# A change to a kernel

A Trainium2 kernel in Tile for eight cores. Each change is traced through the code before it is run; then its result is given, and at the end why.

## The inputs

From the reference program:

~~~python
D_MODEL = 1024
BATCH = 1
SEQ = 512
DEPTH = 2
CHUNK = 64
N_MIXERS = 2
N_A_LAYERS = (DEPTH + 1) // 2
N_B_LAYERS = DEPTH // 2
EPS = 1e-6
NEG_INF = -1e30
GMLP_CHUNK = 128
GMLP_FFN = 6 * D_MODEL
GMLP_HALF = GMLP_FFN // 2
GMLP_GROUPS = 8
GMLP_GROUP_WIDTH = GMLP_HALF // GMLP_GROUPS
HEAD_DIM = 64
N_Q_HEADS = D_MODEL // HEAD_DIM
N_KV_HEADS = 4
Q_PER_KV = N_Q_HEADS // N_KV_HEADS
Q_WIDTH = N_Q_HEADS * HEAD_DIM
KV_WIDTH = N_KV_HEADS * HEAD_DIM
WINDOW = 128
WINDOW_CHUNKS = WINDOW // CHUNK
ROPE_THETA = 10000.0
PEER_HEADS = 8
PEER_KEYS = 128
PEER_EXPERTS = PEER_KEYS * PEER_KEYS
PEER_QUERY_DIM = 256
PEER_HALF = PEER_QUERY_DIM // 2
PEER_TOPK = 16
PEER_TOKEN_BLOCK = 128
kernel_name = "hybrid_gmlp_swa_sink_peer_stream"
_drawn_inputs = setup_float32
def setup_float32(seed: int = 0) -> dict:
    key = jax.random.key(0)
    ks = jax.random.split(key, 24)
    f32 = jnp.float32
    nrm = lambda k, shape, scale: jax.random.normal(k, shape, f32) * scale
    return {
        "x": nrm(ks[0], (BATCH, SEQ, D_MODEL), 1.0),
        "mix_norm_g": 1.0 + nrm(ks[1], (DEPTH, D_MODEL), 0.01),
        "ffn_norm_g": 1.0 + nrm(ks[2], (DEPTH, D_MODEL), 0.01),
        "gmlp_w_in": nrm(ks[3], (N_A_LAYERS, D_MODEL, GMLP_FFN), D_MODEL ** -0.5),
        "gmlp_b_in": nrm(ks[4], (N_A_LAYERS, GMLP_FFN), 0.01),
        "gmlp_ln_g": 1.0 + nrm(ks[5], (N_A_LAYERS, GMLP_HALF), 0.01),
        "gmlp_ln_b": nrm(ks[6], (N_A_LAYERS, GMLP_HALF), 0.01),
        "gmlp_w_s": nrm(ks[7], (N_A_LAYERS, GMLP_GROUPS, GMLP_CHUNK, GMLP_CHUNK), 0.5 * GMLP_CHUNK ** -0.5),
        "gmlp_b_s": 1.0 + nrm(ks[8], (N_A_LAYERS, GMLP_GROUPS, GMLP_CHUNK), 0.1),
        "gmlp_w_out": nrm(ks[9], (N_A_LAYERS, GMLP_HALF, D_MODEL), GMLP_HALF ** -0.5),
        "gmlp_b_out": nrm(ks[10], (N_A_LAYERS, D_MODEL), 0.01),
        "attn_w_qkv": nrm(ks[11], (N_B_LAYERS, D_MODEL, Q_WIDTH + 2 * KV_WIDTH), D_MODEL ** -0.5),
        "attn_b_qkv": nrm(ks[12], (N_B_LAYERS, Q_WIDTH + 2 * KV_WIDTH), 0.01),
        "attn_q_gain": 1.0 + nrm(ks[13], (N_B_LAYERS, HEAD_DIM), 0.01),
        "attn_k_gain": 1.0 + nrm(ks[14], (N_B_LAYERS, HEAD_DIM), 0.01),
        "attn_sinks": nrm(ks[15], (N_B_LAYERS, N_Q_HEADS), 0.5),
        "attn_w_o": nrm(ks[16], (N_B_LAYERS, Q_WIDTH, D_MODEL), Q_WIDTH ** -0.5),
        "attn_b_o": nrm(ks[17], (N_B_LAYERS, D_MODEL), 0.01),
        "peer_w_query": nrm(ks[18], (DEPTH, D_MODEL, PEER_HEADS * PEER_QUERY_DIM), D_MODEL ** -0.5),
        "peer_keys_1": nrm(ks[19], (DEPTH, PEER_KEYS, PEER_HALF), PEER_HALF ** -0.5),
        "peer_keys_2": nrm(ks[20], (DEPTH, PEER_KEYS, PEER_HALF), PEER_HALF ** -0.5),
        "peer_expert_u": nrm(ks[21], (DEPTH, PEER_EXPERTS, D_MODEL), D_MODEL ** -0.5),
        "peer_expert_v": nrm(ks[22], (DEPTH, PEER_EXPERTS, D_MODEL), PEER_HEADS ** -0.5),
    }
def setup_float32(seed=0):
    import zlib
    import numpy as np
    out = dict(_drawn_inputs(seed))
    spreads = {}
    factors = {'gmlp_ln_g': 4.025,
     'gmlp_ln_b': 4.073,
     'attn_b_qkv': 3.53,
     'attn_q_gain': 8.0,
     'attn_k_gain': 8.0,
     'attn_sinks': 8.0,
     'attn_b_o': 3.815}
    for name, (base, spread) in spreads.items():
        noise = np.random.default_rng([zlib.crc32(name.encode()), seed]).standard_normal(out[name].shape)
        drawn = base * np.exp(spread * noise) if base else spread * noise
        out[name] = __import__('jax').numpy.asarray(drawn.astype(out[name].dtype))
    for name, factor in factors.items():
        out[name] = (out[name] * factor).astype(out[name].dtype)
    return out
def setup_inputs():
    return {k: jnp.asarray(v).astype(jnp.bfloat16) for k, v in setup_float32(0).items()}
~~~

## The kernel

This version passes the check below. Parts that the changes do not touch are left out, as marked.

~~~python
import numpy as np
import concourse.bass as bass
from concourse import mybir
ALU = mybir.AluOpType
ACT = mybir.ActivationFunctionType
AX = mybir.AxisListType
F32 = mybir.dt.float32
BF = mybir.dt.bfloat16
F16 = mybir.dt.float16
I32 = mybir.dt.int32
GROUPS = [list(range(8))]
EIGHT = ("core_a", "core_b", "hbm")
# ... lines 13 to 22 left out
def _rope_tables():
    pos = np.arange(512, dtype=np.float64)
    inv = 1.0 / (10000.0 ** (np.arange(0, 64, 2, dtype=np.float64) / 64))
    ang = pos[:, None] * inv[None, :]
    c, s = np.cos(ang), np.sin(ang)
    return np.concatenate([c, c, -s, s], axis=1).astype(np.float32)
CANDS = [(a, b) for a in range(16) for b in range(16) if (a + 1) * (b + 1) <= 16]
def kernel(tc, ins, outs, dbg=None):
# ... lines 31 to 37 stand in the diff
    mask_d = nc.inline_tensor(mask_np, name="mask_tab")
# ... lines 39 to 45 stand in the diff
        _n = [0]
        ET = mybir.EngineType
        ms = tc.manual_schedule(engines={ET.PE, ET.SP, ET.Activation, ET.DVE})
        ms.__enter__()
        def ct(shape, dt, name):
            return cp.tile(shape, dt, name=name)
        KB = 1024
        OFF = dict(WQ=0, UT=32 * KB, V=64 * KB, G=96 * KB, A=128 * KB, X=144 * KB, H=152 * KB, Y=160 * KB)
        def bt(shape, dt, name, region, off=0):
            return bp.tile(shape, dt, name=name, offset=OFF[region] + off)
        def mm(name="mm"):
            _n[0] += 1
            return pp.tile([128, 512], F32, name=f"{name}{_n[0]}", tag="mm", bufs=6)
        def trp():
            _n[0] += 1
            return pp.tile([128, 1024], BF, name=f"tr{_n[0]}", tag="tr", bufs=2)
        V, S, G, T = nc.vector, nc.scalar, nc.gpsimd, nc.tensor
        SP, AQ = nc.sync, nc.scalar
        x_in = ins["x"][0]
        w_in = ins["gmlp_w_in"][0].rearrange("(k p) c -> p k c", p=128)
# ... lines 66 to 84 stand in the diff
        G.dma_start(out=vec[16:32, :], in_=vrow(ins["ffn_norm_g"]))
        G.dma_start(out=vec[32:40, :], in_=vrow(ins["gmlp_b_out"]))
# ... lines 87 to 93 stand in the diff
        xo = bt([64, K], BF, "xo", "UT", 30 * KB)
        SP.dma_start(out=xo[:], in_=x_in[bass.ds(pid * 64, 64), :])
        wsr = ct([128, 128], BF, "wsr")
        SP.dma_start(out=wsr[:], in_=ins["gmlp_w_s"][0, 0])
        bsB = ct([128, 128], BF, "bsB")
        SP.dma_start(out=bsB[:], in_=ins["gmlp_b_s"][0].to_broadcast([128, 128]))
        codeB = ct([128, 64], I32, "codeB")
        SP.dma_start(out=codeB[:], in_=code_d[:, :].to_broadcast([128, 64]))
        wout = bt([128, 3, K], BF, "wout", "G", 24 * KB)
        SP.dma_start(out=wout[:], in_=ins["gmlp_w_out"][0].rearrange("(k p) d -> p k d", p=128))
        ur_at = [
            [("X", 0), ("X", 4)] + [("G", 4 * i) for i in range(6)],
            [("X", 0), ("X", 4)] + [("UT", 16 + 4 * i) for i in range(4)] + [("X", 0), ("X", 4)],
        ]
        ud = [ins["peer_expert_u"][l].rearrange("(a p) d -> p a d", p=128) for l in range(2)]
        vd = [ins["peer_expert_v"][l].rearrange("(a p) d -> p a d", p=128) for l in range(2)]
        wqd = [ins["peer_w_query"][l].rearrange("(k p) c -> p k c", p=128) for l in range(2)]
        ur, wq, kraw, Vt = {}, {}, {}, {}
        def load_u(l, i):
            reg, o = ur_at[l][i]
            ur[l, i] = bt([128, 2, K], BF, f"ur{l}_{i}", reg, o * KB)
            SP.dma_start(out=ur[l, i][:], in_=ud[l][:, i * 2 : i * 2 + 2, :])
        def load_wq(l):
            wq[l] = bt([128, 8, 2048], BF, f"wq{l}", "WQ")
            for i in range(4):
                SP.dma_start(out=wq[l][:, i * 2 : i * 2 + 2, :], in_=wqd[l][:, i * 2 : i * 2 + 2, :])
            kraw[l] = ct([128, 2, 128], BF, f"kraw{l}")
            SP.dma_start(out=kraw[l][:, 0, :], in_=ins["peer_keys_1"][l])
            SP.dma_start(out=kraw[l][:, 1, :], in_=ins["peer_keys_2"][l])
        hold = ct([1, 8], BF, "hold")
        nhold = [0]
        def hold_on(ap):
            SP.dma_start(out=hold[0:1, nhold[0] : nhold[0] + 1], in_=ap)
            nhold[0] += 1
        def load_v(l, after):
            hold_on(after)
            Vt[l] = [bt([128, 4, K], BF, f"V{l}_{i}", "V", i * 8 * KB) for i in range(4)]
            for q4 in range(4):
                for i in range(2):
                    SP.dma_start(
                        out=Vt[l][q4][:, i * 2 : i * 2 + 2, :], in_=vd[l][:, q4 * 4 + i * 2 : q4 * 4 + i * 2 + 2, :]
# ... lines 135 to 146 stand in the diff
        V.memset(mhalf[:], -0.5)
        def rstd_act(out, in_, n):
            p = out.shape[0]
# ... lines 150 to 158 stand in the diff
        hg = [bt([128, 8, 128], F32, f"hg{i}", "UT", (8 + 4 * i) * KB) for i in range(2)]
        ss0 = ct([128, 4], F32, "ss0")
        junk = bt([128, K], BF, "junk", "A", 12 * KB)
        v = bt([128, 4, 384], F32, "v", "A", 0)
        st = ct([128, 2, 4], F32, "st")
        jf = [ct([128, 384], F32, f"jf{i}") for i in range(2)]
        def prep_x(tt):
            tp = trp()
            for dt in range(8):
# ... lines 168 to 173 stand in the diff
                V.tensor_tensor(
                    out=f[:, h], in0=tv3[:, h], in1=mixg[0][:, h].unsqueeze(2).to_broadcast([128, 4, 128]), op=ALU.mult
                )
                S.copy(xh[:, h, cs], f[:, h])
            for h in hs_:
                V.tensor_tensor(out=xl[:, h, cs], in0=f[:, h], in1=xh[:, h, cs], op=ALU.subtract)
            S.activation(junk[:], xs[:, tt, :], ACT.Square, accum_out=ss0[:, tt : tt + 1])
# ... lines 181 to 192 stand in the diff
                out=f[:], in0=vps[tt][:, 0:384], scalar=rs0[:, tt : tt + 1], in1=bvB[:], op0=ALU.mult, op1=ALU.add
            )
            S.activation(v[:, tt, :], f[:], ACT.Gelu_apprx_tanh, accum_out=st[:, 0, tt : tt + 1])
            S.activation(f[:], v[:, tt, :], ACT.Square, accum_out=st[:, 1, tt : tt + 1])
        prep_x(0)
# ... lines 198 to 202 left out
        rsB = bt([128, 512], F32, "rsB", "G", 30 * KB)
        mm_v(2)
        tp = trp()
        T.transpose(tp[:, 0:128], vec[:], ident[:])
        vecT = ct([128, 64], F32, "vecT")
        V.tensor_copy(vecT[:], tp[:, 0:64])
# ... lines 209 to 211 left out
        tp = trp()
        T.transpose(tp[:, 0:128], wsr[:], ident[:])
        wsT = ct([128, 128], BF, "wsT")
        V.tensor_copy(wsT[:], tp[:, 0:128])
        V.memset(wsT[64:128, 0:64], 0.0)
        xT_ = [ct([128, 8, 64], F32, f"xT{i}") for i in range(2)]
        xoT = xT_[1]
        tp = trp()
        for dt in range(8):
            T.transpose(tp[:, dt * 64 : (dt + 1) * 64], xo[:, dt * 128 : (dt + 1) * 128], ident[0:64, 0:64])
        V.tensor_tensor(
            out=xoT[:], in0=tp[:, 0:512].rearrange("p (k t) -> p k t", k=8),
            in1=bout.unsqueeze(2).to_broadcast([128, 8, 64]), op=ALU.add,
        )
        mm_v(3)
# ... lines 227 to 242 stand in the diff
            V.scalar_tensor_tensor(
                out=tcs[:, c3, :], in0=rwp[:, 0:128], scalar=lnb[:, c3 : c3 + 1], in1=bsB[:], op0=ALU.mult, op1=ALU.add
            )
        u = bt([128, 3, 512], F32, "u", "UT", 24 * KB)
# ... lines 247 to 253 left out
        yh = bt([128, 3, 4, 8, 16], BF, "yh", "H", 0)
        yl = bt([128, 3, 4, 8, 16], BF, "yl", "H", 3 * KB)
        ym = [bt([128, 512], F32, f"ym{i}", "A", (12 + 2 * i) * KB) for i in range(2)]
        ym.append(bt([128, 512], F32, "ym2", "A", 0))
        with tc.collective(replica_groups=GROUPS, shared_outs=[stR[:]], sems=1) as cc:
            (sm,) = cc.sems
            cc.remote_dma_broadcast_einops(
                stR[:], st[:].rearrange("p a b -> p (a b)"), remote_sem=sm, repeat="R p f -> S p R f"
            )
            cc.wait_inc(sm, 16, acquire=[stR[:]])
# ... lines 264 to 266 left out
        def mm_u(c3, dts):
            if c3 not in ups:
# ... lines 269 to 301 left out
        V.tensor_reduce(out=sp[:], in_=stR[:].rearrange("p r k -> p k r"), axis=AX.X, op=ALU.add)
        V.tensor_scalar(out=mu[:], in0=sp[:, 0:4], scalar1=1.0 / 3072, scalar2=None, op0=ALU.mult)
        V.tensor_tensor(out=m2[:], in0=mu[:], in1=mu[:], op=ALU.mult)
        V.scalar_tensor_tensor(out=var[:], in0=sp[:, 4:8], scalar=1.0 / 3072, in1=m2[:], op0=ALU.mult, op1=ALU.subtract)
        V.tensor_scalar(out=var[:], in0=var[:], scalar1=0.0, scalar2=1e-6, op0=ALU.max, op1=ALU.add)
        G.tensor_tensor(out=var[:], in0=var[:], in1=mhalf[:], op=ALU.pow)
# ... lines 308 to 358 left out
        def flip_pe(l, h, tag="tr"):
            i, a = h // 2, h % 2
            q = i // 2
            if (l, q) not in UT:
                UT[l, q] = bt([128, 4, 8, 128], BF, f"UT{l}_{q}", "UT", q * 8 * KB)
            tp = trp()[:] if tag == "tr" else mm("f")[:].bitcast(BF)
            for dt in range(8):
                T.transpose(tp[:, dt * 128 : (dt + 1) * 128], ur[l, i][:, a, dt * 128 : (dt + 1) * 128], ident[:])
            dst = UT[l, q][:, (i % 2) * 2 + a].rearrange("p k e -> p (k e)")
            return lambda eng: S.copy(dst, tp) if eng == "S" else V.tensor_copy(dst, tp)
        def flip(l, h, eng, tag="tr"):
            flip_pe(l, h, tag)(eng)
        keyT = [ct([128, 2, 128], BF, f"keyT{l}") for l in range(2)]
        def flip_keys(l):
            tp = trp()
            for i in range(2):
                T.transpose(tp[:, i * 128 : (i + 1) * 128], kraw[l][:, i, :], ident[:])
            V.tensor_copy(keyT[l][:].rearrange("p a n -> p (a n)"), tp[:, 0:256])
        def send_piece(cc, k, send, recv, nh_):
            pat = "R (S p) h d -> S (R p) h d" if nh_ == 2 else "R (S p) d -> S (R p) d"
            cc.remote_dma_broadcast_einops(recv[:], send[:], remote_sem=cc.sems[k], rearrange=pat)
            cc.wait_inc(cc.sems[k], 16, acquire=[recv[:]])
        def sum_pieces(recvs, js, nh_, xout, xin, dts=range(8)):
            acc = mm("acc")
            d0, n, m = dts[0], len(dts), len(js) * 16
            for q, recv in enumerate(recvs):
                for k in range(n):
                    o = acc[:, k * m + q * 16 : k * m + q * 16 + 16]
                    for i in range(nh_):
                        src = recv[:, i, k * 128 : (k + 1) * 128] if nh_ == 2 else recv[:, k * 128 : (k + 1) * 128]
                        T.matmul(o, lhsT=src, rhs=sel[:], start=(i == 0), stop=(i == nh_ - 1))
            ts = slice(js[0] * 16, js[0] * 16 + m)
            V.tensor_tensor(
# ... lines 392 to 426 stand in the diff
            xg = ct([128, 8, 64], F32, "xg")
            sq = ct([128, 8, 64], BF, "sq")
            rsb = ct([128, 64], F32, "rsb")
            hb = ct([128, 8, 64], F16, "hb")
            hl = ct([128, 8, 64], F16, "hl")
            class Norm:
                def __init__(self, xt, gain, ts, out, lo=None):
                    self.xt, self.gain, self.ts, self.out, self.lo = xt, gain, ts, out, lo
                    self.n = ts.stop - ts.start
                    self.p = None
                def square(self, dts=slice(0, 8)):
                    ts, k = self.ts, dts.stop - dts.start
                    S.activation(sq[:, dts, ts], self.xt[:, dts, ts], ACT.Square)
                    V.tensor_tensor(
                        out=xg[:, dts, ts], in0=self.xt[:, dts, ts],
                        in1=self.gain[:, dts].unsqueeze(2).to_broadcast([128, k, self.n]), op=ALU.mult,
                    )
                def total(self, dts=slice(0, 8)):
                    if self.p is None:
                        self.p = mm("ss")
                    for dt in range(dts.start, dts.stop):
                        T.matmul(self.p[:, 0 : self.n], lhsT=onesb[:], rhs=sq[:, dt, self.ts], start=(dt == 0), stop=(dt == 7))
                def scale(self, apply=True):
                    rstd_act(rsb[:, self.ts], self.p[:, 0 : self.n], 1024)
                    self.rb = rsb[:, self.ts].unsqueeze(1).to_broadcast([128, 8, self.n])
# ... lines 452 to 458 stand in the diff
                    V.tensor_tensor(out=self.lo[:, :, ts], in0=xg[:, :, ts], in1=self.out[:, :, ts], op=ALU.subtract)
            tA, tB = slice(0, 48), slice(48, 64)
            nA = Norm(xT_[0], ffng[0], tA, hb, hl)
            nB = Norm(xT_[0], ffng[0], tB, hb, hl)
            f1 = flip_pe(0, 1, "mm")
            f0("V")
            nA.square()
            f1("S")
            nA.total()
            f2 = flip_pe(0, 2)
# ... lines 469 to 475 stand in the diff
        nB.total()
        f5 = flip_pe(0, 5, "mm")
        nB.scale()
        f3("S")
        f4("V")
        fl = [(f5, "S"), (flip_pe(0, 6), "V"), (flip_pe(0, 7, "mm"), "S")]
        if dbg: nc.gpsimd.dma_start(out=dbg["x1"][:, :], in_=xT_[0][:].rearrange("p k t -> p (k t)"))
        tv = ct([128, 8, 16], F32, "tv")
        ti = ct([128, 8, 16], I32, "ti")
# ... lines 485 to 487 left out
        tci = ct([128, 2, 64], I32, "tci")
# ... lines 489 to 494 left out
        G.memset(cand[:], -3.0e38)
        NC = len(CANDS)
        def peer(l, after_send, s_fill, o_hook, finish, fr=()):
            split = l == 0
            qh = bt([128, 16, 64], F16, f"qh{l}", "G", 0)
            ql = bt([128, 16, 64], F16, f"ql{l}", "G", 2 * KB) if split else None
            sc = bt([128, 8, 128], F32, f"sc{l}", "G", 4 * KB)
# ... lines 502 to 505 left out
            with tc.collective(replica_groups=GROUPS, shared_outs=[hT[:]], sems=1) as cc:
                cc.remote_dma_broadcast_einops(
                    hT[:].rearrange("p r k t -> p r (k t)"), hb[:].rearrange("p k t -> p (k t)"),
                    remote_sem=cc.sems[0], repeat="R p f -> S p R f",
                )
                cc.wait_inc(cc.sems[0], 16, acquire=[hT[:]])
# ... lines 512 to 640 left out
            def one_hot(j, hb_):
                tb = j * 2 + hb_
                ts = slice(tb * 8, tb * 8 + 8)
# ... lines 644 to 661 left out
            def send_gate(cc, k, j):
                cc.remote_dma_broadcast_einops(
                    Gr[j][:].rearrange("p r t a -> p r (t a)"), Gs[j][:].rearrange("p s t a -> p s (t a)"),
                    remote_sem=cc.sems[k], rearrange="R p S f -> S p R f",
                )
                cc.wait_inc(cc.sems[k], 16, acquire=[Gr[j][:]])
# ... lines 668 to 673 left out
            with tc.collective(replica_groups=GROUPS, shared_outs=[t[:] for t in Gr[0:2]], sems=2) as cc:
# ... lines 675 to 697 left out
            with tc.collective(replica_groups=GROUPS, shared_outs=[t[:] for t in outs_], sems=8 + len(fr)) as cc:
# ... lines 699 to 718 left out
                for n, (j, cs, i) in enumerate(parts):
                    p = mm("O")
                    w = cs.stop - cs.start
                    for a in range(16):
# ... lines 723 to 726 left out
                        if i == 5 and a == 4:
                            finish(cc, 3, orecv[3])
                            o_hook(5)
                    dst = osend[i][:, cs] if j < 3 else osend[i][:]
                    (V.tensor_copy if n % 2 else S.copy)(dst, p[:, 0:w])
                    if j == 3 or cs.start:
                        send_piece(cc, i, osend[i], orecv[i], 1)
                    if cs.start == 0:
                        mids[j]()
                        o_hook(j)
                finish(cc, 4, orecv[4])
                o_hook(4)
                finish(cc, 5, orecv[5])
        wqkv = [bt([128, 5, 1536], BF, "wqkv0", "G", 0), bt([128, 3, 1536], BF, "wqkv1", "Y", 0)]
        wo = bt([128, 8, K], BF, "wo", "G", 16 * KB)
# ... lines 742 to 748 left out
        snk = ct([128, 16], BF, "snk")
        sinkB = ct([128, 2, 2, 2], F32, "sinkB")
        msink = ct([128, 8], F32, "msink")
        h16 = ct([128, 8, 64], F16, "h16")
# ... lines 753 to 759 stand in the diff
                G.memset(bq[:], 0.0)
                SP.dma_start(out=bq[0:1, :], in_=ins["attn_b_qkv"][:, :])
                for i in range(2):
                    SP.dma_start(out=rope[i * 64 : i * 64 + 64, :], in_=rope_d[bass.ds(pid * 64, 64), :])
                SP.dma_start(out=mcolB[:], in_=mask_d[bass.ds(pid, 1), 0:1].to_broadcast([128, 1]))
                SP.dma_start(out=gq[:, 0, :], in_=ins["attn_q_gain"][:, :].to_broadcast([128, 64]))
                SP.dma_start(out=gq[:, 1, :], in_=ins["attn_k_gain"][:, :].to_broadcast([128, 64]))
                SP.dma_start(out=snk[:], in_=ins["attn_sinks"][:, :].to_broadcast([128, 16]))
                SP.dma_start(out=wqkv[1][:], in_=wd[:, 5:8, :])
                for i in range(2, 6):
                    load_u(1, i)
            if k == 1:
                load_u(1, 0)
                load_u(1, 1)
                SP.dma_start(out=wqkv[0][:, 0:3, :], in_=wd[:, 0:3, :])
                SP.dma_start(out=wqkv[0][:, 3:5, :], in_=wd[:, 3:5, :])
                flip_keys(1)
            if k == 2:
                for g2 in range(2):
                    V.tensor_copy(
# ... lines 780 to 785 stand in the diff
                for i in range(2):
                    V.tensor_tensor(out=rt[:, i, 0, :], in0=rope[:, 0:64], in1=gq[:, i, :], op=ALU.mult)
                    V.tensor_tensor(out=rt[:, i, 1, 0:32], in0=rope[:, 64:96], in1=gq[:, i, 32:64], op=ALU.mult)
                    V.tensor_tensor(out=rt[:, i, 1, 32:64], in0=rope[:, 96:128], in1=gq[:, i, 0:32], op=ALU.mult)
                V.tensor_scalar(out=rtq[:], in0=rt[:, 0], scalar1=0.125, scalar2=None, op0=ALU.mult)
            if k == 3:
                aA.square()
            if k == 5:
                aA.total()
                aA.scale()
            if k == 4:
                for h in range(3):
                    fa.append(flip_pe(1, h, "mm"))
                fa[0]("V")
                fa[1]("S")
        def finish0(cc, i, recv):
            j, dts = [(0, range(8)), (1, range(8)), (2, range(8)), (3, range(4)), (3, range(4, 6)), (3, range(6, 8))][i]
            sum_pieces([recv], [j], 1, xT_[1], xT_[0], dts)
# ... lines 804 to 822 left out
        G.tensor_tensor(out=xb[:], in0=xT_[1][:], in1=bo.unsqueeze(2).to_broadcast([128, 8, 64]), op=ALU.add)
# ... lines 824 to 826 left out
        def proj(out, dt, c0, w):
            if dt < 8:
                T.matmul(out, lhsT=h16[:, dt, :], rhs=w_at(dt)[:, c0 : c0 + w], start=(dt == 0), stop=False)
            else:
                T.matmul(out, lhsT=first[:, 0:64], rhs=bq[:, c0 : c0 + w], start=False, stop=True)
# ... lines 832 to 837 left out
        kk = ct([128, 256], F16, "kk")
        vv = ct([128, 256], F16, "vv")
        kvr = [bt([64, 8, 256], F16, f"kvr{i}", "A", i * 4 * KB) for i in range(2)]
        wk = bt([128, 256], F32, "wk", "A", 8 * KB)
        wk2 = bt([128, 256], F32, "wk2", "A", 9 * KB)
# ... lines 843 to 845 left out
        wsk = bt([128, 256], F32, "wsk", "H", 2 * KB)
        q16 = bt([128, 512], F16, "q16", "H", 0)
        qf16 = bt([128, 512], F16, "qf16", "H", 1 * KB)
        hss = [ct([128, 8], F32, f"hss{i}") for i in range(2)]
        h3 = lambda ap: ap.rearrange("p (h d) -> p h d", d=64)
        def rope_sin(out, src, tab, pr, n):
            for lo, hi in ((0, 32), (32, 0)):
                V.tensor_tensor(
                    out=h3(out)[:, :, lo : lo + 32], in0=h3(src)[:, :, hi : hi + 32],
                    in1=tab[pr, lo : lo + 32].unsqueeze(1).to_broadcast([pr.stop - pr.start, n, 32]), op=ALU.mult,
                )
# ... lines 857 to 863 stand in the diff
                cc.wait_inc(cc.sems[i], 16, acquire=[kvr[i][:]])
            S.activation(wsk[pk, :], pk_[pk, 0:256], ACT.Square)
            rope_sin(wk2[pk, :], pk_[pk, 0:256], rt[:, 1, 1, :], pk, 4)
            S.copy(vv[0:64, :], pv_[0:64, 0:256])
            V.tensor_reduce(out=hk, in_=h3(wsk[pk, :]), axis=AX.X, op=ALU.add)
            rstd_act(hk, hk, 64)
# ... lines 870 to 877 stand in the diff
            send_kv(1, vv[0:64, :])
        hold_on(kvr[1][0:1, 7, 255:256].bitcast(BF))
        wd = ins["attn_w_o"][0].rearrange("(k p) d -> p k d", p=128)
        for i in range(4):
            SP.dma_start(out=wo[:, i * 2 : i * 2 + 2, :], in_=wd[:, i * 2 : i * 2 + 2, :])
        S.activation(wsq[:], pq[:], ACT.Square)
        S.copy(q16[:], pq[:])
        V.tensor_reduce(out=hss[0][:], in_=h3(wsq[:]), axis=AX.X, op=ALU.add)
        rstd_act(hss[0][:], hss[0][:], 64)
        rope_sin(wq2[:], q16[:], rtq[:, 1, :], aq, 8)
        V.tensor_tensor(out=h3(wq1[:]), in0=h3(q16[:]), in1=rtq[:, 0, :].unsqueeze(1).to_broadcast([128, 8, 64]), op=ALU.mult)
        V.tensor_tensor(out=wq1[:], in0=wq1[:], in1=wq2[:], op=ALU.add)
        kg = lambda ap: ap.rearrange("p (k g d) -> p k g d", k=2, g=4)
        V.tensor_tensor(
            out=qf16[:].rearrange("p (g k d) -> p k g d", g=4, k=2), in0=kg(wq1[:]),
            in1=hss[0][:].rearrange("p (k g) -> p k g", k=2).unsqueeze(3).to_broadcast([128, 2, 4, 64]), op=ALU.mult,
        )
# ... lines 895 to 902 stand in the diff
            for hg in range(2):
                T.transpose(tk16[:, hg * 64 : hg * 64 + 64], kk[ps_, hg * 128 : (hg + 1) * 128], ident16[ps_, ps_])
            V.tensor_copy(kT[:, :, c0 : c0 + 64], tk16[:, 0:128].rearrange("p (g t) -> p g t", g=2))
        qT = bt([128, 2, 4, 64], F16, "qT", "A", 14336)
        tq16 = trp()[:].bitcast(F16)
        flip_k(1, 0, mm("tk")[:].bitcast(F16))
# ... lines 909 to 918 stand in the diff
                    rows = slice(kv2 * 64, kv2 * 64 + 64)
                    g = hg * 2 + gp
                    T.matmul(
                        sps[kv2][:, g * 128 : (g + 1) * 128], lhsT=qT[rows, hg, gp * 2 : gp * 2 + 2, :].rearrange("p g t -> p (g t)"),
                        rhs=kT[rows, hg, :], start=False, stop=True, skip_group_check=True,
                    )
        nmx = ct([128, 8], F32, "nmx")
        se = ct([128, 8], F32, "se")
        den = ct([128, 8], F32, "den")
        pe = bt([128, 8, 128], F16, "pe", "H", 2 * KB)
        pn = bt([128, 8, 128], F16, "pn", "H", 4 * KB)
# ... lines 930 to 937 stand in the diff
            for g in range(b * 4, b * 4 + 4):
                S.activation(
# ... lines 940 to 947 stand in the diff
        def soft_scale(b):
            V.tensor_tensor(out=den[:, bs[b]], in0=den[:, bs[b]], in1=se[:, bs[b]], op=ALU.add)
            V.reciprocal(den[:, bs[b]], den[:, bs[b]])
            for g in range(b * 4, b * 4 + 4):
                V.tensor_scalar(out=pn[:, g, :], in0=pe[:, g, :], scalar1=den[:, g : g + 1], scalar2=None, op0=ALU.mult)
        op = mm("op")
        oT = bt([128, 8, 64], F16, "oT", "A", 13 * KB)
        xps = [mm("xp0"), mm("xp1")]
        kts = lambda kv2: [hg * 4 + kv2 * 2 + gp for hg in range(2) for gp in range(2)]
        tpps = {}
        def flip_p(b):
            tpp16 = tpps[b] = trp()[:].bitcast(F16)
            for g in range(4):
                T.transpose(tpp16[:, g * 128 : (g + 1) * 128], pn[:, b * 4 + g, :], ident16[:])
        def copy_p(b, cp):
            cp(pT[:, bs[b], :].rearrange("p g t -> p (g t)"), tpps[b][:, 0:512])
        def attend(b):
            for hg in range(2):
                for gp in range(2):
                    g = b * 4 + hg * 2 + gp
                    kt = hg * 4 + b * 2 + gp
                    c0 = (hg * 2 + b) * 64
                    for g2 in range(2):
                        T.matmul(
                            op[g2 * 64 : g2 * 64 + 64, kt * 64 : kt * 64 + 64], lhsT=vv[:, c0 : c0 + 64],
                            rhs=pT[:, g, g2 * 64 : g2 * 64 + 64], start=True, stop=True,
                        )
        def copy_o(b):
            o5 = oT[:].rearrange("p (h k g) t -> p h k g t", h=2, k=2)[:, :, b]
            S.copy(o5, op[:].rearrange("p (h k g t) -> p h k g t", h=2, k=2, g=2)[:, :, b])
        def out_proj(b, h):
            for dt in range(4):
                for i, kt in enumerate(kts(b)):
                    c0 = (h * 4 + dt) * 128
                    T.matmul(
                        xps[h][:, dt * 64 : (dt + 1) * 64], lhsT=wo[:, kt, c0 : c0 + 128], rhs=oT[:, kt, :],
# ... lines 984 to 1004 stand in the diff
            out_proj(1, h)
# ... lines 1006 to 1021 stand in the diff
        fr += [bt([16, 8, w], BF, f"fr{j}", "WQ", o * KB) for j, w, o in ((3, 512, 16), (4, 256, 24), (5, 256, 28))]
        fo = [bt([128, K], BF, f"fo{j}", "Y", j * 2 * KB) for j in range(4)]
        xtok = bt([128, K], F32, "xtok", "Y", 9 * KB)
# ... lines 1025 to 1032 stand in the diff
                G.tensor_copy(xpad[:, :, :, 0:16], xT_[0][:].rearrange("p k (j t) -> p k j t", j=4))
                for h in range(2):
                    p = mm("xt")
                    for i in range(4):
                        T.transpose(
                            p[:, i * 128 : (i + 1) * 128], xpad[:, h * 4 + i].rearrange("p j t -> p (j t)"), identf[:]
                        )
                    S.copy(xtok[:, h * 512 : h * 512 + 512], p[:])
        def finish1(cc, i, recv):
            js = slice(min(i, 3) * 32, min(i, 3) * 32 + 16)
            j = min(i, 3)
            cols = [slice(0, 512), slice(512, K)] if i < 3 else [[slice(0, 512)], [slice(512, 768)], [slice(768, K)]][i - 3]
            for cs in cols:
                acc = mm("acc")
                w = cs.stop - cs.start
                src = recv[:, cs] if i < 3 else recv[:]
                T.matmul(acc[:, 0:w], lhsT=sel8[:].rearrange("p r t -> p (r t)"), rhs=src, start=True, stop=True)
                V.tensor_tensor(out=fo[j][js, cs], in0=acc[js, 0:w], in1=xtok[js, cs], op=ALU.add)
            cs = slice(cols[0].start, cols[-1].stop)
            cc.remote_dma_broadcast_einops(fr[i][:], fo[j][js, cs], remote_sem=cc.sems[8 + i], repeat="R p f -> S p R f")
            cc.wait_inc(cc.sems[8 + i], 16, acquire=[fr[i][:]])
            nc.sync.dma_start(out=out_d[j][:, :, cs], in_=fr[i][:])
        peer(1, after_send1, s_fill1, lambda k: None, finish1, fr)
        ms.__exit__(None, None, None)
~~~

## The check

Each version is built for the chip and then run in the instruction-level simulator with its race detector on. The run must end, and the outputs must be finite and agree with the reference within bounds. A version can fail by a data race, a semaphore race, a deadlock, NaN or inf, wrong values, a read of memory that it has not written, or a refusal by the build. The simulator fills memory that was never written with NaN and refuses most reads of bytes that still belong to an earlier tile. Tile gives a tile its slot at its first write; tiles of one tag take their slots in the order in which the code first writes them, while other ready work may be reordered; a deadlock over slots is found when the kernel is built. The race detector takes semaphore waits and drains, with what follows from them, as order. Queue order serves between TensorE's matmuls and transposes, except in the row-tile case below; on another engine it does not order a compute instruction's write after an earlier compute instruction's read, whatever the distance. It also counts as data races, when nothing orders them, two engines on one PSUM bank and 32-partition quadrant, reads included; two matmuls from different row tiles of one tiling mode into one bank and quadrant; and two Pool instructions in which different Q7 cores both read or both write the same 16 partitions, the cores being counted from each operand's start partition. A wait on an engine's compute instruction covers its earlier compute instructions. Most reads of SBUF or PSUM bytes last written under another tensor's name are refused, padding included.

## Change 1, to the kernel above

~~~diff
--- before.py
+++ after.py
@@ -31,7 +31,6 @@
     nc = tc.nc
     K = 1024
     PS = bass.MemoryType.PSUM
-    pid = nc.partition_id()
     rope_d = nc.inline_tensor(_rope_tables(), name="rope_tab")
     mask_np = np.zeros((8, 128), np.float32)
     mask_np[0, :64] = -1e30
@@ -39,7 +38,6 @@
     code_np = np.zeros((1, 64), np.int32)
     code_np[0, : len(CANDS)] = [a * 16 + b for a, b in CANDS]
     code_d = nc.inline_tensor(code_np, name="code_tab")
-    id_d = nc.inline_tensor(np.eye(128, dtype=np.float32), name="ident_tab")
     with tc.tile_pool(name="const", bufs=1) as cp, tc.tile_pool(name="big", bufs=1) as bp, tc.tile_pool(
         name="ps", bufs=1, space=PS
     ) as pp:
@@ -66,19 +64,27 @@
         xs = bt([128, 4, K], BF, "xs", "V", 0)
         S.preload_act_table_set("gelu_apprx_tanh_and_others")
         wraw = bt([128, 8, 768], BF, "wraw", "V", 16 * KB)
-        identf = ct([128, 128], F32, "identf")
-        AQ.dma_start(out=identf[:], in_=id_d[:, :])
+        onesb = ct([128, 128], BF, "onesb")
+        V.memset(onesb[:], 1.0)
+        dif_i = ct([128, 128], I32, "dif_i")
+        G.iota(dif_i[:], [[1, 128]], base=0, channel_multiplier=-1)
         vec = ct([128, 128], BF, "vec")
         V.memset(vec[:], 0.0)
         vrow = lambda ap: ap.rearrange("l (k p) -> (l k) p", p=128)
         AQ.dma_start(out=vec[0:16, :], in_=vrow(ins["mix_norm_g"]))
+        wps = mm("warm")
+        for _ in range(24):
+            T.matmul(wps[:, 0:128], lhsT=onesb[:], rhs=onesb[:], start=True, stop=True)
+        ident = ct([128, 128], BF, "ident")
+        V.tensor_scalar(out=ident[:], in0=dif_i[:], scalar1=0, scalar2=None, op0=ALU.is_equal)
         wv = lambda i: SP.dma_start(
             out=wraw[:, i * 4 : i * 4 + 4, 384:768], in_=w_in[:, i * 4 : i * 4 + 4, bass.ds(pid * 384 + 3072, 384)]
         )
         xload = lambda tt: SP.dma_start(out=xs[:, tt, :], in_=x_in[tt * 128 : (tt + 1) * 128, :])
         xload(0)
+        xload(1)
+        pid = nc.sync.partition_id()
         wv(0)
-        xload(1)
         wv(1)
         xload(2)
         xload(3)
@@ -87,7 +93,7 @@
         G.dma_start(out=vec[40:48, :], in_=vrow(ins["attn_b_o"]))
         G.dma_start(out=vec[51:54, :], in_=vrow(ins["gmlp_ln_g"]))
         G.dma_start(out=vec[54:57, :], in_=vrow(ins["gmlp_ln_b"]))
-        G.dma_start(out=vec[48:51, :], in_=ins["gmlp_b_in"][0, bass.ds(pid * 384, 384)].rearrange("(k p) -> k p", p=128))
+        SP.dma_start(out=vec[48:51, :], in_=ins["gmlp_b_in"][0, bass.ds(pid * 384, 384)].rearrange("(k p) -> k p", p=128))
         bvB = ct([128, 384], BF, "bvB")
         SP.dma_start(out=bvB[:], in_=ins["gmlp_b_in"][0:1, bass.ds(pid * 384 + 3072, 384)].to_broadcast([128, 384]))
         SP.dma_start(out=wraw[:, :, 0:384], in_=w_in[:, :, bass.ds(pid * 384, 384)])
@@ -135,12 +141,7 @@
                     )
         for i in range(8):
             load_u(0, i)
-        ident = ct([128, 128], BF, "ident")
-        V.tensor_copy(ident[:], identf[:])
-        onesf = ct([128, 128], F32, "onesf")
-        V.memset(onesf[:], 1.0)
-        onesb = ct([128, 128], BF, "onesb")
-        V.memset(onesb[:], 1.0)
+        identf = ct([128, 128], F32, "identf")
         epst = ct([128, 1], F32, "epst")
         V.memset(epst[:], 1e-6)
         mhalf = ct([128, 4], F32, "mhalf")
@@ -150,9 +151,6 @@
             S.activation(out, in_, ACT.Ln, bias=epst[128 - p : 128, :], scale=1.0 / n)
             S.activation(out, out, ACT.Exp, scale=-0.5)
         mixT = ct([128, 16], F32, "mixT")
-        tp = trp()
-        T.transpose(tp[:, 0:16], vec[0:16, :], ident[0:16, 0:16])
-        V.tensor_copy(mixT[:], tp[:, 0:16])
         mixg = [mixT[:, 0:8], mixT[:, 8:16]]
         xh = bt([128, 8, 512], BF, "xh", "V", 8 * KB)
         xl = bt([128, 8, 512], BF, "xl", "UT", 0)
@@ -168,6 +166,10 @@
                 T.transpose(tp[:, dt * 128 : (dt + 1) * 128], xs[:, tt, dt * 128 : (dt + 1) * 128], ident[:])
             cs = slice(tt * 128, tt * 128 + 128)
             tv3 = tp[:].rearrange("p (k t) -> p k t", k=8)
+            if tt == 0:
+                tp = trp()
+                T.transpose(tp[:, 0:16], vec[0:16, :], ident[0:16, 0:16])
+                V.tensor_copy(mixT[:], tp[:, 0:16])
             f = hg[tt % 2]
             hs_ = [slice(0, 4), slice(4, 8)]
             for h in hs_:
@@ -181,12 +183,13 @@
         vps = {}
         def mm_v(tt):
             p = vps[tt] = mm("v")
-            for i, xx in enumerate((xh, xl)):
-                for dt in range(8):
-                    T.matmul(
-                        p[:, 0:384], lhsT=xx[:, dt, tt * 128 : (tt + 1) * 128], rhs=wraw[:, dt, 384:768],
-                        start=(dt == 0 and i == 0), stop=(dt == 7 and i == 1),
-                    )
+            for dts in (range(0, 4), range(4, 8)):
+                for i, xx in enumerate((xh, xl)):
+                    for dt in dts:
+                        T.matmul(
+                            p[:, 0:384], lhsT=xx[:, dt, tt * 128 : (tt + 1) * 128], rhs=wraw[:, dt, 384:768],
+                            start=(dt == 0 and i == 0), stop=(dt == 7 and i == 1),
+                        )
         def out_v(tt):
             f = jf[tt % 2]
             V.scalar_tensor_tensor(
@@ -227,16 +230,27 @@
         rs0 = ct([128, 4], F32, "rs0")
         V.tensor_scalar(out=rs0[:], in0=ss0[:], scalar1=1.0 / K, scalar2=1e-6, op0=ALU.mult, op1=ALU.add)
         G.tensor_tensor(out=rs0[:], in0=rs0[:], in1=mhalf[:], op=ALU.pow)
-        diag = bt([128, 4, 128], F32, "diag", "H", 6 * KB)
-        for tt in range(4):
-            V.tensor_scalar(out=diag[:, tt, :], in0=identf[:], scalar1=rs0[:, tt : tt + 1], scalar2=None, op0=ALU.mult)
+        V.tensor_copy(identf[:], ident[:])
+        diag = bt([128, 2, 4, 128], BF, "diag", "H", 6 * KB)
+        rsh = ct([128, 4], BF, "rsh")
+        rs2 = ct([128, 2, 4], F32, "rs2")
+        V.tensor_copy(rsh[:], rs0[:])
+        V.tensor_copy(rs2[:, 0], rsh[:])
+        V.tensor_tensor(out=rs2[:, 1], in0=rs0[:], in1=rs2[:, 0], op=ALU.subtract)
+        for i in range(2):
+            for tt in range(4):
+                V.tensor_scalar(
+                    out=diag[:, i, tt, :], in0=ident[:], scalar1=rs2[:, i, tt : tt + 1], scalar2=None, op0=ALU.mult
+                )
         for tt in range(4):
             out_v(tt)
         rwp = mm("rw")
         T.matmul(rwp[:, 0:128], lhsT=onesb[:], rhs=wsT[:], start=True, stop=True)
         rsB_p = mm("rsB")
-        for t2 in range(4):
-            T.matmul(rsB_p[:, t2 * 128 : (t2 + 1) * 128], lhsT=onesf[:], rhs=diag[:, t2, :], start=True, stop=True)
+        for i in range(2):
+            T.matmul(
+                rsB_p[:], lhsT=onesb[:], rhs=diag[:, i].rearrange("p t c -> p (t c)"), start=(i == 0), stop=(i == 1)
+            )
         S.copy(rsB[:], rsB_p[:])
         tcs = ct([128, 3, 128], F32, "tcs")
         for c3 in range(3):
@@ -392,35 +406,38 @@
                 out=xout[:, d0 : d0 + n, ts], in0=acc[:, 0 : n * m].rearrange("p (k t) -> p k t", k=n),
                 in1=xin[:, d0 : d0 + n, ts], op=ALU.add,
             )
-        gsend = [bt([128, 2, K], BF, f"gsend{j}", "V", j * 4 * KB) for j in range(4)]
-        grecv = [bt([128, 2, K], BF, f"grecv{j}", "V", (16 + j * 4) * KB) for j in range(4)]
-        with tc.collective(replica_groups=GROUPS, shared_outs=[t[:] for t in grecv], sems=4) as cc:
+        gp = [(j, slice(0, K)) for j in range(3)] + [(3, slice(0, 512)), (3, slice(512, 768)), (3, slice(768, K))]
+        gsend, grecv = [], []
+        for i, (j, cs) in enumerate(gp):
+            o, w = j * 4 * KB + cs.start * 4, cs.stop - cs.start
+            gsend.append(bt([128, 2, w], BF, f"gsend{i}", "V", o))
+            grecv.append(bt([128, 2, w], BF, f"grecv{i}", "V", 16 * KB + o))
+        with tc.collective(replica_groups=GROUPS, shared_outs=[t[:] for t in grecv], sems=6) as cc:
+            def mm_o(p, j, cs, c3):
+                for i, w in enumerate((yh, yl)):
+                    T.matmul(
+                        p[:, 0 : cs.stop - cs.start], lhsT=w[:, c3, j].rearrange("p s i -> p (s i)"), rhs=wout[:, c3, cs],
+                        start=(c3 == 0 and i == 0), stop=(c3 == 2 and i == 1),
+                    )
+            def out_o(i, p, o, w):
+                S.copy(gsend[i][:, 0, o : o + w], p[:, 0:w])
+                V.tensor_tensor(out=gsend[i][:, 1, o : o + w], in0=p[:, 0:w], in1=gsend[i][:, 0, o : o + w], op=ALU.subtract)
+            hf_ = [slice(0, 512), slice(512, K)]
             ops = {(j, hf): mm("o") for j in range(3) for hf in range(2)}
-            def mm_o(j, hfs, c3):
-                for i, w in enumerate((yh, yl)):
-                    for hf in hfs:
-                        T.matmul(
-                            ops[j, hf][:], lhsT=w[:, c3, j].rearrange("p s i -> p (s i)"),
-                            rhs=wout[:, c3, hf * 512 : hf * 512 + 512],
-                            start=(c3 == 0 and i == 0), stop=(c3 == 2 and i == 1),
-                        )
-            def out_o(j, hf):
-                cs = slice(hf * 512, hf * 512 + 512)
-                S.copy(gsend[j][:, 0, cs], ops[j, hf][:])
-                V.tensor_tensor(out=gsend[j][:, 1, cs], in0=ops[j, hf][:], in1=gsend[j][:, 0, cs], op=ALU.subtract)
             for c3 in range(3):
                 for j in range(3):
-                    mm_o(j, range(2), c3)
+                    for hf in range(2):
+                        mm_o(ops[j, hf], j, hf_[hf], c3)
             for j in range(3):
                 for hf in range(2):
-                    out_o(j, hf)
+                    out_o(j, ops[j, hf], hf * 512, 512)
                 send_piece(cc, j, gsend[j], grecv[j], 2)
-            for hf in range(2):
-                ops[3, hf] = mm("o")
+            for i in range(3, 6):
+                p = mm("o")
                 for c3 in range(3):
-                    mm_o(3, (hf,), c3)
-                out_o(3, hf)
-            send_piece(cc, 3, gsend[3], grecv[3], 2)
+                    mm_o(p, 3, gp[i][1], c3)
+                out_o(i, p, 0, gp[i][1].stop - gp[i][1].start)
+                send_piece(cc, i, gsend[i], grecv[i], 2)
             flip_keys(0)
             f0 = flip_pe(0, 0)
             sum_pieces(grecv[0:3], range(3), 2, xT_[0], xoT)
@@ -452,7 +469,10 @@
                     if apply:
                         self.apply()
                 def apply(self):
-                    V.tensor_tensor(out=self.out[:, :, self.ts], in0=xg[:, :, self.ts], in1=self.rb, op=ALU.mult)
+                    for d in (slice(0, 4), slice(4, 8)) if self.n == 64 else (slice(0, 8),):
+                        V.tensor_tensor(
+                            out=self.out[:, d, self.ts], in0=xg[:, d, self.ts], in1=self.rb[:, d], op=ALU.mult
+                        )
                 def low(self):
                     ts = self.ts
                     V.tensor_tensor(out=xg[:, :, ts], in0=xg[:, :, ts], in1=self.rb, op=ALU.mult)
@@ -469,7 +489,8 @@
             f3 = flip_pe(0, 3, "mm")
             f2("V")
             nA.scale(False)
-            sum_pieces(grecv[3:4], [3], 2, xT_[0], xoT)
+            for i, d in ((3, range(4)), (4, range(4, 6)), (5, range(6, 8))):
+                sum_pieces(grecv[i : i + 1], [3], 2, xT_[0], xoT, d)
         nB.square()
         f4 = flip_pe(0, 4)
         nA.apply()
@@ -753,7 +774,7 @@
         sk = sinkB[:].rearrange("p k g q -> p (k g q)")
         aA = Norm(xT_[1], mixg[1], tA, h16)
         aB = Norm(xT_[1], mixg[1], tB, h16)
-        fa = []
+        fa, prev = [], []
         def during_out0(k):
             wd = ins["attn_w_qkv"][0].rearrange("(k p) c -> p k c", p=128)
             if k == 0:
@@ -780,6 +801,7 @@
                         sinkB[g2 * 64 : g2 * 64 + 64].rearrange("p k g q -> p g k q"),
                         snk[g2 * 64 : g2 * 64 + 64, :].rearrange("p (g k q e) -> p g k q e", g=2, k=2, q=2)[:, :, :, :, g2],
                     )
+                prev.append((nc.vector.partition_id() + 7) % 8)
                 V.tensor_scalar(out=msink[:], in0=sk, scalar1=-1.0, scalar2=None, op0=ALU.mult)
                 V.memset(mrow[:], 0.0)
                 V.tensor_copy(mrow[:, :, 64:128], mcolB[:].unsqueeze(1).to_broadcast([128, 4, 64]))
@@ -857,7 +879,6 @@
         pk = slice(64, 128)
         hk = hss[1][pk, 0:4]
         aq = slice(0, 128)
-        prev = (pid + 7) % 8
         with tc.collective(replica_groups=GROUPS, shared_outs=[t[:] for t in kvr], sems=2) as cc:
             def send_kv(i, src):
                 cc.remote_dma_broadcast_einops(kvr[i][:], src, remote_sem=cc.sems[i], repeat="R p f -> S p R f")
@@ -870,8 +891,8 @@
             V.tensor_tensor(
                 out=h3(wk[pk, :]), in0=h3(pk_[pk, 0:256]), in1=rt[pk, 1, 0, :].unsqueeze(1).to_broadcast([64, 4, 64]), op=ALU.mult
             )
-            V.tensor_tensor(out=wk[pk, :], in0=wk[pk, :], in1=wk2[pk, :], op=ALU.add)
-            V.tensor_tensor(
+            G.tensor_tensor(out=wk[pk, :], in0=wk[pk, :], in1=wk2[pk, :], op=ALU.add)
+            G.tensor_tensor(
                 out=h3(kk[pk, :]), in0=h3(wk[pk, :]), in1=hk.unsqueeze(2).to_broadcast([64, 4, 64]), op=ALU.mult
             )
             send_kv(0, kk[pk, :])
@@ -895,8 +916,10 @@
         sps = [mm("as0"), mm("as1")]
         for kv2 in range(2):
             T.matmul(sps[kv2][:], lhsT=first[:], rhs=mrow[:].rearrange("p g k -> p (g k)"), start=True, stop=True)
-        fa.append(flip_pe(1, 5, "mm"))
         fa[4]("S")
+        for h in (5, 6):
+            fa.append(flip_pe(1, h, "mm"))
+        fa[5]("S")
         kT = bt([128, 2, 128], F16, "kT", "A", 15360)
         def flip_k(half, c0, tk16):
             ps_ = slice(half * 64, half * 64 + 64)
@@ -909,10 +932,9 @@
         for g in range(4):
             T.transpose(tq16[:, g * 128 : (g + 1) * 128], qf16[:, g * 128 : (g + 1) * 128], ident16[:])
         S.copy(qT[:].rearrange("p h g t -> p g h t"), tq16[:, 0:512].rearrange("p (g h t) -> p g h t", g=4, h=2))
-        V.tensor_copy(kk[0:64, :], kvr[0][:, bass.ds(prev, 1), :].rearrange("p o f -> p (o f)"))
+        V.tensor_copy(kk[0:64, :], kvr[0][:, bass.ds(prev[0], 1), :].rearrange("p o f -> p (o f)"))
         flip_k(0, 64, trp()[:].bitcast(F16))
-        V.tensor_copy(vv[64:128, :], kvr[1][:, bass.ds(prev, 1), :].rearrange("p o f -> p (o f)"))
-        fa[5]("V")
+        V.tensor_copy(vv[64:128, :], kvr[1][:, bass.ds(prev[0], 1), :].rearrange("p o f -> p (o f)"))
         for hg in range(2):
             for gp in range(2):
                 for kv2 in range(2):
@@ -930,8 +952,8 @@
         pT = bt([128, 8, 128], F16, "pT", "H", 6 * KB)
         bs = [slice(b * 4, b * 4 + 4) for b in range(2)]
         s3 = lambda b: sps[b][:].rearrange("p (g k) -> p g k", g=4)
-        fa.append(flip_pe(1, 6, "mm"))
-        fa.append(flip_pe(1, 7, "mm"))
+        for h in (7, 8, 9):
+            fa.append(flip_pe(1, h, "mm" if h != 8 else "tr"))
         for b in range(2):
             V.tensor_reduce(out=nmx[:, bs[b]], in_=s3(b), axis=AX.X, op=ALU.max, negate=True)
             V.tensor_tensor(out=nmx[:, bs[b]], in0=nmx[:, bs[b]], in1=msink[:, bs[b]], op=ALU.min)
@@ -940,8 +962,8 @@
                     pe[:, g, :], sps[b][:, g % 4 * 128 : g % 4 * 128 + 128], ACT.Exp, bias=nmx[:, g : g + 1],
                     accum_out=den[:, g : g + 1],
                 )
-        V.tensor_tensor(out=se[:], in0=sk, in1=nmx[:], op=ALU.add)
-        S.activation(se[:], se[:], ACT.Exp)
+            V.tensor_tensor(out=se[:, bs[b]], in0=sk[:, bs[b]], in1=nmx[:, bs[b]], op=ALU.add)
+            S.activation(se[:, bs[b]], se[:, bs[b]], ACT.Exp)
         fa[6]("V")
         load_u(1, 6)
         load_u(1, 7)
@@ -984,21 +1006,20 @@
                         start=(b == 0 and i == 0 and dt == 0), stop=(i == 3), skip_group_check=True,
                     )
         soft_scale(0)
-        fa.append(flip_pe(1, 8, "mm"))
         flip_p(0)
         copy_p(0, V.tensor_copy)
+        fa[7]("V")
         soft_scale(1)
         attend(0)
         copy_o(0)
-        fa[7]("V")
-        flip_p(1)
-        copy_p(1, S.copy)
-        fa[8]("V")
         out_proj(0, 0)
         out_proj(0, 1)
+        flip_p(1)
+        copy_p(1, V.tensor_copy)
         attend(1)
         copy_o(1)
-        fa.append(flip_pe(1, 9, "mm"))
+        fa[8]("V")
+        fa[9]("S")
         pN = Norm(xT_[0], ffng[1], slice(0, 64), hb)
         for h in range(2):
             dts = slice(h * 4, h * 4 + 4)
@@ -1006,16 +1027,17 @@
             V.tensor_tensor(
                 out=xT_[0][:, dts], in0=xps[h][:, 0:256].rearrange("p (k t) -> p k t", k=4), in1=xb[:, dts], op=ALU.add
             )
-            pN.square(dts)
-        fa[9]("V")
+        for h in range(2):
+            pN.square(slice(h * 4, h * 4 + 4))
         for h in range(10, 12):
-            fa.append(flip_pe(1, h, "mm" if h % 2 else "tr"))
-        pN.total()
-        fa.append(flip_pe(1, 12))
+            fa.append(flip_pe(1, h, "mm"))
+        pN.total(slice(0, 4))
+        pN.total(slice(4, 8))
+        for h in (12, 13):
+            fa.append(flip_pe(1, h))
         pN.scale()
-        fa[10]("S")
-        fa[11]("V")
-        fa[12]("S")
+        for h, e in zip(range(10, 14), "SVSV"):
+            fa[h](e)
         if dbg: nc.gpsimd.dma_start(out=dbg["x3"][:, :], in_=xT_[0][:].rearrange("p k t -> p (k t)"))
         out_d = outs[0][0].rearrange("(r j t) d -> j t r d", j=4, t=16)
         fr = [bt([16, 8, K], BF, f"fr{j}", "UT", j * 16 * KB) for j in range(2)] + [bt([16, 8, K], BF, "fr2", "WQ", 0)]
@@ -1025,8 +1047,8 @@
         def after_send1():
             S.preload_act_table_set("gelu_apprx_tanh_and_others")
         def s_fill1(a):
-            if a < 3:
-                flip(1, 13 + a, "S")
+            if a < 2:
+                flip(1, 14 + a, "S")
             if a == 2:
                 xpad = bt([128, 8, 4, 32], F32, "xpad", "G", 20 * KB)
                 G.memset(xpad[:], 0.0)
~~~

### Trace

1. Hunks in the diff's order.
- `pid` moves to `nc.sync.partition_id()`, and `id_d` goes.
- Start: `onesb`, `dif_i` (G.iota), 24 warm matmuls in an mm slot, `ident` by `is_equal`; `xload(1)` moves earlier.
- `vec[48:51]` loads from SP. `onesf` goes; `identf` is filled later.
- The `mixT` transpose moves into `prep_x(0)`; `mm_v` loops are reordered.
- `diag` becomes bf16 high and low, [128,2,4,128]; `rsh`, `rs2` are new.
- `gsend/grecv`: six pieces, 6 sems. `Norm.apply` is split for n = 64. `sum_pieces` runs three times for block 3.
- `prev` is made on DVE at k == 2.
- Two K-side tensor_tensors on partitions 64..127 move from V to G.
- Flips 5 to 13 change place, and 8 and 10 also tag; `se` goes per half; the `pN` squares move to a loop of their own and the total is split; `s_fill1` flips 14 and 15.

2. Who uses the SP-only `pid`? The printed uses are `wv`, `vec[48:51]`, `bvB`, `wraw[:, :, 0:384]`, `xo`, `rope` and `mcolB`, all `SP.dma_start`. `wv` is a lambda, and `pid` is bound before `wv(0)`. `prev[0]` is used only by two `V.tensor_copy` reads, after k == 2 appended it. Closed for the printed lines.

3. Is `ident` right? The iota gives column minus partition, so `is_equal` 0 gives 1 on the diagonal, exact in bf16. `onesb` is memset before the warm matmuls. `wps` is never read and its 24 groups each start and stop. `identf` is written by `V.tensor_copy(identf[:], ident[:])` before its printed reader, the `xpad` transpose. Other readers would be in left-out lines.

4. Does rebinding `tp` in `prep_x(0)` break `tv3`? `tv3 = tp[:]...` is taken first and keeps the old tile. The two live tr tiles fill bufs=2; `mixT` is copied before the first multiply by `mixg[0]`. Fine.

5. `mm_v`: first trip dts 0..3, i=0, dt=0 has start; middle trips (i=1 of the first half, i=0 of the second) have neither flag; the last, i=1, dt=7, has stop. All 16 products are included.

6. `diag` takes 2·4·128·2 = 2048 bytes, as the F32 [128,4,128] did. rs0 = bf16 high + (rs0 − high), the low part rounded again, so the relative error is near 2^-17. Each of the two matmuls covers all 512 columns, the first with start and the second with stop. In const, `dif_i` takes 512 bytes against 512 for `onesf`; `rsh` and `rs2` add 40 bytes before padding.

7. Pieces: (3, 0:512) lies at 12288 for 2048 bytes, (3, 512:768) at 14336 for 1024, (3, 768:1024) at 15360 for 1024, ending at 16384, where `grecv` starts; that ends at 32768. Each piece waits on its own `cc.sems[k]` for 16. `sum_pieces` gets n = 4, 2, 2 blocks against widths 512, 256, 256, at token slice 48:64. It closes.

8. Flips: with fa[3] and fa[4] added in left-out lines, the list then grows 5,6, 7,8,9, 10,11, 12,13, and every call follows its append. `s_fill1` adds 14 and 15. `UT[1,2]` (16..24 KB) covers `ur[1,2]` and `ur[1,3]`, last read by flip 7, before `fa[8]`. `UT[1,3]` covers `ur[1,4]` and `ur[1,5]`, last read by flip 11, before `fa[12]`.

9. Slots: could the tr tag deadlock, as flip 8 stays in tr until `fa[8]("V")`, after both `flip_p`? With two bufs, flip 8 holds one; `flip_p(0)` takes the other, released by `copy_p(0, V.tensor_copy)`; `flip_p(1)` takes that one again. A slot comes from the free pool, so a strict alternation is not imposed. For mm, at flip 9 the live ones are as0, as1, f6, f7, f9: five. At xp1 they are f9, op, xp0, xp1, f7 already copied. No cycle.

10. `pN.total(slice(0, 4))` starts at dt 0 and the second call stops at dt 7, in one `self.p`. `apply` on halves slices `xg`, `rb` and `out` alike. `se[:, bs[b]]` is written before `soft_scale(b)` reads it. All close.

11. The G pair: `G.tensor_tensor(out=wk[pk, :], ...)` and `G.tensor_tensor(out=h3(kk[pk, :]), in0=h3(wk[pk, :]), in1=hk...)`, with `pk = slice(64, 128)`. Operands are in SBUF, as Pool needs; `wk`, `wk2` and `hk` come from V and S with waits made by Tile. The two use one core mapping, so no core reads what another wrote.

12. Does that mapping agree with the other Pool work? The cores count from an operand's start partition. Here core 0 reads and writes 64..79. `G.tensor_tensor(out=xb[:], in0=xT_[1][:], in1=bo...)` starts at 0, so core 4 reads and writes 64..79. Different cores therefore both read, and both write, the same 16 partitions. The check counts that as a data race, with no condition on equal bytes, unless a wait orders the pair.

13. Is there such a wait? The wk add waits on `wk` and `wk2`, made by V from the projection in PSUM and `rt`. The kk multiply adds `hk` from S. The projection comes from `h16`, a norm of `xT_[1]`, which `xb` only reads. `xb` itself is consumed by `in1=xb[:, dts]` in the output projection, long after `send_kv(0, ...)`. So no printed data path leads from the end of `xb` to the wk add. The Trainium skill's GPSIMD page says that consecutive Pool instructions are not a barrier between Q7 cores: a core starts the next one when its own share is done. Queue order does not close this.

14. Could the old code meet it? Those two ops were on V, and the other printed Pool compute (`bq`, `cand`, `var`, `rs0`, `xb`, `xpad`) starts at partition 0. Later Pool work is safer: the `xpad` memset waits for `wo` bytes, read after the attention, which depends on `kk`. Left-out lines 804 to 845 could hold a Pool wait, and what the collective's entry waits for is not printed.

15. Weighing: values, slots, bytes and semaphore counts close. The remaining fault is the unordered Pool pair `xb` and the wk add, with cores 4 and 0 on partitions 64..79 (and likewise up to 127). It does not alter values, so the detector would be first to object. The doubt is a wait in lines not printed, or one Tile adds. The forecast is a data race.

Verdict before the run: it fails with a data race (chance of passing: 45 in 100).

### Result

The version passed the check.

## Why change 1 passed

A near version was refused by the build:

~~~text
AssertionError: Invalid engine Pool for AP AP(tensor=DRamTensorHandle(name='gmlp_b_in', shape=VecI64([1, 6144]), dtype=dt.bfloat16, base_partition=0, manual_sbuf_range=None, manual_base_name=None, donated_from=None), offset=RuntimeValue(val=BinaryOp(left=RuntimeValue(val=RegisterHandle(name="SP_tmp_partition_id_144", engine=SP), min_val=0, max_val=7, guaranteed_mod_val=0, out_of_modulus=1), right=RuntimeValue(val=384, min_val=384, max_val=384, guaranteed_mod_val=0, out_of_modulus=384), op=mult), min_val=0, max_val=2688, guaranteed_mod_val=0, out_of_modulus=384), ap=[[128, 3], [1, 128]], const_val=None, runtime_checks=(), dep_tracking_offset=None)
~~~

From that version to this one:

~~~diff
--- before.py
+++ after.py
@@ -94,5 +94,5 @@
         G.dma_start(out=vec[51:54, :], in_=vrow(ins["gmlp_ln_g"]))
         G.dma_start(out=vec[54:57, :], in_=vrow(ins["gmlp_ln_b"]))
-        G.dma_start(out=vec[48:51, :], in_=ins["gmlp_b_in"][0, bass.ds(pid * 384, 384)].rearrange("(k p) -> k p", p=128))
+        SP.dma_start(out=vec[48:51, :], in_=ins["gmlp_b_in"][0, bass.ds(pid * 384, 384)].rearrange("(k p) -> k p", p=128))
         bvB = ct([128, 384], BF, "bvB")
         SP.dma_start(out=bvB[:], in_=ins["gmlp_b_in"][0:1, bass.ds(pid * 384 + 3072, 384)].to_broadcast([128, 384]))
~~~

The easiest break is the engine that owns `pid`. `pid = nc.sync.partition_id()` puts the value in a register of SP, so a DMA whose address uses `pid` has to be issued by SP. This rule comes from the message.

The changed line obeys it: `SP.dma_start(out=vec[48:51, :], in_=ins["gmlp_b_in"][0, bass.ds(pid * 384, 384)]...`. The other printed `pid` uses (`wv`, `bvB`, `wraw[:, :, 0:384]`, `xo`, `rope`, `mcolB`) are SP DMAs too, and the DVE reads use `prev`, built from `nc.vector.partition_id()`.

The near version differs only in issuing that load from `G`. Its refusal fits: `Invalid engine Pool`, tensor `gmlp_b_in`, register `SP_tmp_partition_id_144` with `engine=SP`, multiplied by 384, and the access `[[128, 3], [1, 128]]`, which is the three-row view of the source that fills `vec[48:51]`. In the kernel before the change `pid = nc.partition_id()` served the same `G.dma_start`, so what protected it was that value not being tied to SP alone.

The near version was refused at the build, so it never reached the simulator. This pass settles nothing about the chip.

The trace in hindsight. Step 15 went wrong. It forecast "the unordered Pool pair `xb` and the wk add". Step 13 had found only that "no printed data path leads from the end of `xb` to the wk add", and step 14 had left open a Pool wait. Absence of a printed path was taken as absence of order.

The core count in step 12 is right: core 4 serves partitions 64..79 for `xb`, core 0 for the pair starting at 64. The run reported no race there. The printed code does not show which wait orders the pair, and the passing version has no detected fault in it.

Step 2 listed every printed use of `pid` and correctly closed the real risk, but it did not state the rule that an SP register binds a DMA to SP, and step 15 did not name that as the riskiest access. `nc.sync.partition_id()` beside the move from `G` to `SP` showed it.

To carry over. When a change replaces a general partition id by one engine's own, list every address that uses it and check that the same engine issues each access. An order that the printed lines fail to show is open, not a found race.
